# Rescheduling of the final layer-norm tail on the Pool queue, with a held expert scatter and a doubly looped overflow path

A Trainium2 kernel in Tile, reviewed for correctness before it was run.

## The reference

~~~python
import jax, jax.numpy as jnp
from jax import lax
import numpy as np
D_MODEL = 1024
BATCH = 1
SEQ = 512
DEPTH = 1
CHUNK = 64
HEAD_DIM = 64
N_HEADS_A = 8
N_HEADS_B = 8
WIDTH_A = N_HEADS_A * HEAD_DIM
WIDTH_B = N_HEADS_B * HEAD_DIM
LEFT_CHUNKS = 8
BAND = (LEFT_CHUNKS + 1) * CHUNK
MAX_REL = 128
N_REL = 2 * MAX_REL + 1
SB_BLOCK = 128
N_EXPERTS = 16
N_GROUPS = 4
EXPERTS_PER_GROUP = N_EXPERTS // N_GROUPS
TOP_K = 2
D_EXPERT = 512
ALPHA = (2 * DEPTH) ** 0.25
BETA_INIT = (8 * DEPTH) ** -0.25
LN_EPS = 1e-5
SPLIT_A = 3 * WIDTH_A
SPLIT_B = SPLIT_A + 3 * WIDTH_B
PROJ_COLS = SPLIT_B + 2 * D_MODEL
kernel_name = "hybrid_chunked_relpos_stickbreaking_grouped_moe_deepnorm"
def layer_norm(x, g, b):
    xf = x.astype(jnp.float32)
    mu = jnp.mean(xf, axis=-1, keepdims=True)
    var = jnp.mean(jnp.square(xf - mu), axis=-1, keepdims=True)
    return ((xf - mu) * lax.rsqrt(var + LN_EPS)).astype(x.dtype) * g + b
def chunked_relpos_attention(q, k, v, rel_bias):
    b, h, s, dh = q.shape
    n_chunks = s // CHUNK
    pad = LEFT_CHUNKS * CHUNK
    k_pad = jnp.pad(k, ((0, 0), (0, 0), (pad, 0), (0, 0)))
    v_pad = jnp.pad(v, ((0, 0), (0, 0), (pad, 0), (0, 0)))
    q_chunks = q.reshape(b, h, n_chunks, CHUNK, dh).transpose(2, 0, 1, 3, 4)
    qi = jnp.arange(CHUNK)[:, None]
    kj = jnp.arange(BAND)[None, :]
    dist = pad + qi - kj
    rel_idx = jnp.clip(dist, -MAX_REL, MAX_REL) + MAX_REL
    bias = rel_bias[:, rel_idx].astype(jnp.float32)
    scale = dh ** -0.5
    def one_chunk(args):
        c, qc = args
        start = c * CHUNK
        kb = lax.dynamic_slice_in_dim(k_pad, start, BAND, axis=2)
        vb = lax.dynamic_slice_in_dim(v_pad, start, BAND, axis=2)
        scores = jnp.einsum('bhqd,bhkd->bhqk', qc, kb).astype(jnp.float32) * scale + bias
        valid = (kj + start - pad) >= 0
        scores = jnp.where(valid[None, None], scores, -jnp.inf)
        p = jax.nn.softmax(scores, axis=-1).astype(v.dtype)
        return jnp.einsum('bhqk,bhkd->bhqd', p, vb)
    out = lax.map(one_chunk, (jnp.arange(n_chunks), q_chunks))
    return out.transpose(1, 2, 0, 3, 4).reshape(b, h, s, dh)
def stick_breaking_attention(q, k, v):
    b, h, s, dh = q.shape
    n_blocks = s // SB_BLOCK
    scale = dh ** -0.5
    q_blocks = q.reshape(b, h, n_blocks, SB_BLOCK, dh).transpose(2, 0, 1, 3, 4)
    key_pos = jnp.arange(s)
    def one_block(args):
        blk, qb = args
        q_pos = blk * SB_BLOCK + jnp.arange(SB_BLOCK)
        z = jnp.einsum('bhqd,bhkd->bhqk', qb, k).astype(jnp.float32) * scale
        before = (key_pos[None, :] < q_pos[:, None])[None, None]
        log_beta = jax.nn.log_sigmoid(z)
        log_keep = jnp.where(before, jax.nn.log_sigmoid(-z), 0.0)
        suffix = lax.cumsum(log_keep, axis=3, reverse=True) - log_keep
        a = jnp.where(before, jnp.exp(log_beta + suffix), 0.0).astype(v.dtype)
        return jnp.einsum('bhqk,bhkd->bhqd', a, v)
    out = lax.map(one_block, (jnp.arange(n_blocks), q_blocks))
    return out.transpose(1, 2, 0, 3, 4).reshape(b, h, s, dh)
def hybrid_mixer(x, w_in, rel_bias, w_up_a, w_up_b, w_out):
    b, s, _ = x.shape
    proj = x @ w_in
    qkv_a, qkv_b, gate_logits = jnp.split(proj, [SPLIT_A, SPLIT_B], axis=-1)
    def to_heads(t, n):
        return t.reshape(b, s, 3, n, HEAD_DIM).transpose(2, 0, 3, 1, 4)
    qa, ka, va = to_heads(qkv_a, N_HEADS_A)
    qb, kb, vb = to_heads(qkv_b, N_HEADS_B)
    ya = chunked_relpos_attention(qa, ka, va, rel_bias)
    yb = stick_breaking_attention(qb, kb, vb)
    ya = ya.transpose(0, 2, 1, 3).reshape(b, s, WIDTH_A) @ w_up_a
    yb = yb.transpose(0, 2, 1, 3).reshape(b, s, WIDTH_B) @ w_up_b
    gate_a, gate_b = jnp.split(jax.nn.sigmoid(gate_logits), 2, axis=-1)
    return (gate_a * ya + gate_b * yb) @ w_out
def grouped_top2_moe(x, w_router, b_router, w_gate, w_up, w_down):
    b, s, d = x.shape
    x2d = x.reshape(b * s, d)
    logits = x2d.astype(jnp.float32) @ w_router.astype(jnp.float32) + b_router.astype(jnp.float32)
    probs = jax.nn.softmax(logits, axis=-1)
    grouped = probs.reshape(-1, N_GROUPS, EXPERTS_PER_GROUP)
    group_idx = jnp.argmax(jnp.max(grouped, axis=-1), axis=-1)
    in_group = jnp.take_along_axis(grouped, group_idx[:, None, None], axis=1)[:, 0]
    top_w, top_i = lax.top_k(in_group, TOP_K)
    top_w = top_w / jnp.sum(top_w, axis=-1, keepdims=True)
    expert_id = group_idx[:, None] * EXPERTS_PER_GROUP + top_i
    combine = jnp.sum(jax.nn.one_hot(expert_id, N_EXPERTS, dtype=jnp.float32) * top_w[..., None], axis=1)
    combine = combine.astype(x.dtype)
    out = jnp.zeros_like(x2d)
    for e in range(N_EXPERTS):
        hdn = jax.nn.silu(x2d @ w_gate[e]) * (x2d @ w_up[e])
        out = out + combine[:, e:e + 1] * (hdn @ w_down[e])
    return out.reshape(b, s, d)
def setup_inputs(seed: int = 0) -> dict:
    key = jax.random.key(seed)
    ks = jax.random.split(key, 16)
    f32 = jnp.float32
    col_scale = np.ones((PROJ_COLS,), np.float32)
    col_scale[2 * WIDTH_A:3 * WIDTH_A] = BETA_INIT
    col_scale[SPLIT_A + 2 * WIDTH_B:SPLIT_B] = BETA_INIT
    x = jax.random.normal(ks[0], (BATCH, SEQ, D_MODEL), f32)
    w_in = jax.random.normal(ks[1], (DEPTH, D_MODEL, PROJ_COLS), f32) * D_MODEL ** -0.5 * jnp.asarray(col_scale)
    rel_bias = jax.random.normal(ks[2], (DEPTH, N_HEADS_A, N_REL), f32) * 0.1
    w_up_a = jax.random.normal(ks[3], (DEPTH, WIDTH_A, D_MODEL), f32) * WIDTH_A ** -0.5 * BETA_INIT
    w_up_b = jax.random.normal(ks[4], (DEPTH, WIDTH_B, D_MODEL), f32) * WIDTH_B ** -0.5 * BETA_INIT
    w_out = jax.random.normal(ks[5], (DEPTH, D_MODEL, D_MODEL), f32) * D_MODEL ** -0.5 * BETA_INIT
    ln1_g = 1.0 + 0.02 * jax.random.normal(ks[6], (DEPTH, D_MODEL), f32)
    ln1_b = 0.02 * jax.random.normal(ks[7], (DEPTH, D_MODEL), f32)
    w_router = jax.random.normal(ks[8], (D_MODEL, N_EXPERTS), f32) * D_MODEL ** -0.5
    b_router = 0.01 * jax.random.normal(ks[9], (N_EXPERTS,), f32)
    w_gate = jax.random.normal(ks[10], (DEPTH, N_EXPERTS, D_MODEL, D_EXPERT), f32) * D_MODEL ** -0.5 * BETA_INIT
    w_up = jax.random.normal(ks[11], (DEPTH, N_EXPERTS, D_MODEL, D_EXPERT), f32) * D_MODEL ** -0.5 * BETA_INIT
    w_down = jax.random.normal(ks[12], (DEPTH, N_EXPERTS, D_EXPERT, D_MODEL), f32) * D_EXPERT ** -0.5 * BETA_INIT
    ln2_g = 1.0 + 0.02 * jax.random.normal(ks[13], (DEPTH, D_MODEL), f32)
    ln2_b = 0.02 * jax.random.normal(ks[14], (DEPTH, D_MODEL), f32)
    return {"x": x, "w_in": w_in, "rel_bias": rel_bias, "w_up_a": w_up_a, "w_up_b": w_up_b,
            "w_out": w_out, "ln1_g": ln1_g, "ln1_b": ln1_b, "w_router": w_router,
            "b_router": b_router, "w_gate": w_gate, "w_up": w_up, "w_down": w_down,
            "ln2_g": ln2_g, "ln2_b": ln2_b}
def reference(x, w_in, rel_bias, w_up_a, w_up_b, w_out, ln1_g, ln1_b, w_router,
              b_router, w_gate, w_up, w_down, ln2_g, ln2_b):
    for l in range(DEPTH):
        mixed = hybrid_mixer(x, w_in[l], rel_bias[l], w_up_a[l], w_up_b[l], w_out[l])
        x = layer_norm(ALPHA * x + mixed, ln1_g[l], ln1_b[l])
        ffn = grouped_top2_moe(x, w_router, b_router, w_gate[l], w_up[l], w_down[l])
        x = layer_norm(ALPHA * x + ffn, ln2_g[l], ln2_b[l])
    return x
_drawn_inputs = setup_inputs
def setup_inputs(seed=0):
    import zlib
    import numpy as np
    out = dict(_drawn_inputs(seed))
    spreads = {}
    factors = {'rel_bias': 8.0, 'w_up_a': 4.006, 'b_router': 16.346, 'ln2_g': 7.529, 'ln2_b': 7.885}
    for name, (base, spread) in spreads.items():
        noise = np.random.default_rng([zlib.crc32(name.encode()), seed]).standard_normal(out[name].shape)
        drawn = base * np.exp(spread * noise) if base else spread * noise
        out[name] = __import__('jax').numpy.asarray(drawn.astype(out[name].dtype))
    for name, factor in factors.items():
        out[name] = (out[name] * factor).astype(out[name].dtype)
    return out
~~~

## The kernel before

This version passed the check below.

Parts that the change does not touch are left out, as marked.

~~~python
from contextlib import ExitStack
import concourse.bass as bass
import concourse.tile as tile
from concourse import mybir
from concourse._compat import with_exitstack
F32 = mybir.dt.float32
F32R = mybir.dt.float32r
BF = mybir.dt.bfloat16
I32 = mybir.dt.int32
AF = mybir.ActivationFunctionType
OP = mybir.AluOpType
AX = mybir.AxisListType
P = 128
S = 512
D = 1024
KT = D // P
NT = S // P
HD = 64
NE = 16
DE = 512
CAP = 128
NS = 3
NR = NE - NS
SMALL = 10
TWICE = NE - 3, NE - 1
FINAL = NE - 3
HS = 64
ALPHA = 2.0 ** 0.25
EPS = 1e-5
SCALE = HD ** -0.5
NEG = -1.0e30
BIG = 16384
TINY = 2.0 ** -126
NG = 8
NRAW = 24
GB = 1
NRAW3 = 11
AHEAD = 4
LOADC = 2, 0
GENERAL = 12, 3
SPX = 1
PLAIN0 = 4
RAW1 = 2
EARLY = 2
RING = 4
NXG = 2
LASTP = 180
WARM = 8
# ... lines 49 to 52 left out
def kernel_body(ctx: ExitStack, tc: tile.TileContext, xT, x, wq, wv, relr, wupa, wupb, wout,
                      ln1g, ln1b, wrt, brt, gbc, wg, wu, wd, ln2g, ln2b, out):
    nc = tc.nc
    PSUM = bass.MemoryType.PSUM
    def sb(name, bufs=1, side="left"):
        return tc.tile_pool(name=name, bufs=bufs, side=side, reuse_waits="tile")
    def ps(name):
        return tc.tile_pool(name=name, bufs=1, space=PSUM, reuse_waits="tile")
    const = ctx.enter_context(sb("const"))
    ring = ctx.enter_context(sb("ring"))
    dram = ctx.enter_context(tc.tile_pool(name="dram", bufs=1, space=bass.MemoryType.DRAM))
    ctx.enter_context(nc.allow_non_contiguous_dma(reason="row layouts"))
    x1d = dram.tile([S, D], F32, name="x1d")
    x1k = dram.tile([S, D], F32, name="x1k")
    jp = const.tile([P, P], I32, name="jp")
    nc.gpsimd.iota(jp, pattern=[[1, P]], base=0, channel_multiplier=-1)
    ident = const.tile([P, P], F32, name="ident")
    nc.vector.tensor_scalar(ident, jp, 0.0, None, op0=OP.is_equal)
    identb = const.tile([P, P], BF, name="identb")
    nc.vector.tensor_scalar(identb, jp, 0.0, None, op0=OP.is_equal)
    tri = const.tile([P, P], BF, name="tri")
    nc.vector.tensor_scalar(tri, jp, 0.0, None, op0=OP.is_gt)
    mhalf = const.tile([P, 1], F32, name="mhalf")
    nc.gpsimd.memset(mhalf, -0.5)
    ones = const.tile([P, P], BF, name="ones")
    nc.gpsimd.memset(ones, 1.0)
    slots = const.tile([P, P], F32, name="slots")
    nc.gpsimd.iota(slots, pattern=[[1, P]], base=1, channel_multiplier=0,
                   allow_small_or_imprecise_dtypes=True)
    c4 = const.tile([P, 4], F32, name="c4")
    nc.gpsimd.iota(c4, pattern=[[-1, 4]], base=4, channel_multiplier=0, allow_small_or_imprecise_dtypes=True)
    tie = const.tile([P, 4, 4], F32, name="tie")
    nc.gpsimd.iota(tie, pattern=[[-1, 4], [1, 4]], base=0, channel_multiplier=0, allow_small_or_imprecise_dtypes=True)
    nc.vector.tensor_scalar(tie, tie, 0.0, -TINY, op0=OP.is_lt, op1=OP.mult)
    tokf = const.tile([P, NT, NE], F32, name="tokf")
    nc.gpsimd.iota(tokf, pattern=[[P, NT], [0, NE]], base=BIG, channel_multiplier=1,
                   allow_small_or_imprecise_dtypes=True)
    part = const.tile([P, 1], BF, name="part")
    nc.gpsimd.iota(part, pattern=[[0, 1]], base=0, channel_multiplier=1, allow_small_or_imprecise_dtypes=True)
    aux = const.tile([P, NT], BF, name="aux")
    nc.gpsimd.iota(aux, pattern=[[P, NT]], base=-BIG, channel_multiplier=0,
                   allow_small_or_imprecise_dtypes=True)
    ordered, pe_order = [False], [False]
    def ko(ins):
        pe = pe_order[0] and ins.ins.engine == mybir.EngineType.PE
        return tc.keep_in_program_order(ins) if ordered[0] or pe else ins
    def split_hi(raw, eng="a"):
        hi = ring.tile([P, 1024], F32R, name="whi", bufs=RING)
        lo = ring.tile([P, 1024], F32R, name="wlo", bufs=RING)
# ... lines 102 to 112 left out
    def split_w(src):
        raw = raw1.tile([P, 1024], F32, name="raw", bufs=RAW1)
        nc.sync.dma_start(raw, src)
        return split(raw)
    def busy(o, n):
        for _ in range(n):
            ko(nc.tensor.matmul(o.rearrange("p (k f) -> p k f", k=4), ones, ones[:, None, :].to_broadcast([P, 4, P]),
                                start=True, stop=True))
    def mm3(o, ahi, alo, bhi, blo, start, stop):
# ... lines 122 to 135 left out
    sbmask = at.tile([P, P], BF, name="sbmask")
    nc.vector.tensor_scalar(sbmask, jp, 0.0, NEG, op0=OP.is_ge, op1=OP.mult)
    xhi = xpool.tile([P, KT, S], F32R, name="xhi")
    xlo = xpool.tile([P, KT, S], F32R, name="xlo")
    VT = []
    OH = [opool.tile([P, 4, S], F32R, name=f"ohi{b}") for b in range(2)]
    OL = [opool.tile([P, 4, S], F32R, name=f"olo{b}") for b in range(2)]
    def load_x(c, first):
        raw = at.tile([P, 1024], F32, name="xr", bufs=2)
        if c == 0:
            w = raw1.tile([P, 1024], F32, name="raw", bufs=RAW1)
            hi = ring.tile([P, 1024], F32R, name="whi", bufs=RING)
            lo = ring.tile([P, 1024], F32R, name="wlo", bufs=RING)
# ... lines 149 to 151 left out
        for k, cs in enumerate(parts):
            n = 2 // len(parts)
            nc.sync.dma_start(raw[:, cs].rearrange("p (k t) -> p k t", k=n),
                              xT[(2 * c + k) * P:(2 * c + k + n) * P].rearrange("(k p) t -> p k t", p=P))
# ... lines 156 to 165 left out
    def values(b):
        VT.append(at.tile([P, NT, 512], F32, name=f"v{b}"))
        acc = [aps.tile([P, 512], F32, name="s" if i < 2 else "tp", bufs=2) for i in range(NT)]
# ... lines 169 to 179 left out
    def project(col, done, psum=None):
        st = {}
        def step(kt):
            if kt == 0:
                st["w"] = split_w(wq[col])
                st["o"] = psum() if psum else aps.tile([P, S], F32, name="pj", bufs=3)
# ... lines 186 to 191 left out
    def qk_proj(b, pr):
        heads = [[], []]
        sgn = -SCALE if b == 0 else SCALE
        def q_done(pq):
            for h in range(2):
                hs = slice(h * HD, (h + 1) * HD)
                q = at.tile([P, S], F32R, name="q", bufs=4)
# ... lines 199 to 202 left out
        def k_done(pk):
            for h in range(2):
                hs = slice(h * HD, (h + 1) * HD)
                k1 = at.tile([P, S], F32R, name="k1", bufs=4)
                k2 = at.tile([P, S], F32R, name="k2", bufs=4)
# ... lines 208 to 214 left out
    def scores(hd, i, mask):
# ... lines 216 to 218 left out
        s = aps.tile([P, S], F32, name="s", bufs=2)
# ... lines 220 to 225 left out
    class Head:
# ... lines 227 to 231 left out
        def softmax(self, i):
            if i == 0:
                self.tb = at.tile([P, S], F32, name="bt", bufs=2)
# ... lines 235 to 237 left out
                self.st = at.tile([P, 3, NT], F32, name="st", bufs=2)
# ... lines 239 to 241 left out
            l = at.tile([P, S - P * (1 - i % 2)], F32, name=f"l{i % 2}")
            nc.vector.tensor_tensor_reduce(l[:, :n], s[:, :n], self.tb[:, S - n:], scale=1.0, scalar=-NEG,
                                           op0=OP.add, op1=OP.min, accum_out=st[:, 0, i:i + 1])
            p = at.tile([P, n], F32, name=f"p{i}", bufs=2 if i else 1)
# ... lines 246 to 250 left out
        def sticks(self, i):
            n = (i + 1) * P
            s = scores(self.hd, i, True)
            kp = at.tile([P, S - P * (1 - i % 2)], F32, name=f"l{i % 2}")
            nc.scalar.activation(kp[:, :n], s[:, :n], AF.Sigmoid, scale=-1.0)
            bt = at.tile([P, S], F32, name="bt", bufs=2)
            nc.scalar.activation(bt[:, :n], s[:, :n], AF.Sigmoid)
            g = at.tile([P, S - P * (1 - i % 2)], F32, name=f"g{i % 2}")
            nc.vector.tensor_tensor_scan(g[:, :n][:, ::-1], kp[:, :n][:, ::-1], kp[:, :n][:, ::-1],
                                         1.0, op0=OP.mult, op1=OP.bypass)
            p = at.tile([P, n], F32, name=f"p{i}", bufs=2 if i else 1)
# ... lines 262 to 264 left out
        def T(self, u):
            if u == 0:
                self.pT = at.tile([P, 1280], F32, name="pT", bufs=3)
            tp = aps.tile([P, S], F32, name="tp", bufs=2)
# ... lines 269 to 288 left out
    for n in range(NG):
        c, b = divmod(n, 2)
        early[c, b] = gpool.tile([P, S], F32, name=f"ge{n}")
# ... lines 292 to 298 left out
    busy(aps.tile([P, S], F32, name="pv", bufs=1), WARM)
# ... lines 300 to 305 left out
    def products(pi):
        b, pr = pairs[pi]
        pv = aps.tile([P, S], F32, name="pv", bufs=1)
        off = 0
        for j in range(NT):
            n = S - j * P
            for h in range(2):
                H = heads_[2 * pi + h]
# ... lines 314 to 320 left out
    for k in range(2 * len(pairs)):
# ... lines 322 to 326 left out
        H = Head(b, pr, k % 2, heads[k % 2])
        if k % 2 == 0:
            nxt = None
            if k // 2 + 1 < len(pairs):
                Q, K, nxt = qk_proj(*pairs[k // 2 + 1])
                F = [Q, K]
            else:
                F = [queue, queue]
# ... lines 335 to 376 left out
    xn = [raw3.tile([P, D], F32, name=f"raw{NRAW + 8 + i}") for i in range(NT)]
    lnw = x1p.tile([P, 2, D], F32, name="lnw")
    nc.scalar.dma_start(lnw[:, 0], ln1g.to_broadcast([P, D]))
    nc.scalar.dma_start(lnw[:, 1], ln1b.to_broadcast([P, D]))
    wr = mp.tile([P, KT, NE], F32, name="wr")
    nc.scalar.dma_start(wr, wrt.rearrange("(k p) e -> p k e", p=P))
    gb = mp.tile([P, 2, KT], F32, name="gb")
    nc.scalar.dma_start(gb, gbc)
    onesf = mp.tile([P, P], F32, name="onesf")
    nc.gpsimd.memset(onesf, 1.0)
    br = mp.tile([1, NE], F32, name="br")
    nc.scalar.dma_start(br, brt)
    wrb = mp.tile([P, KT, NE], F32, name="wrb")
# ... lines 390 to 393 left out
    MH, ML = ([raw3.tile([P, KT, P], F32R, name=f"raw{NRAW + 2 * i + n}") for i in range(NT)] for n in range(2))
    rsum = mp.tile([P, 2, NE], F32, name="rsum")
# ... lines 396 to 398 left out
    pgb = mps.tile([P, 2, NE], F32, name="tx")
    nc.tensor.matmul(pgb, onesf, rsum, start=True, stop=True)
    gbw = mp.tile([P, 2, NE], F32, name="gbw")
    nc.vector.tensor_copy(gbw, pgb)
    wo = []
    for c2 in range(KT // 2):
        gates = {}
        for c in (2 * c2, 2 * c2 + 1):
            for b in range(2):
                if (c, b) in early:
                    g = early[c, b]
                else:
                    g = gpool.tile([P, S], F32, name=f"ge{(2 * c + b) % NG}")
                    run(gate(c, b, g, lambda: mps.tile([P, S], F32, name="a", bufs=3)))
                gates[c, b] = g
        for b, wup in enumerate((wupa, wupb)):
            hi, lo = split_w(wup[c2])
            for c in (2 * c2, 2 * c2 + 1):
                g = gates[c, b]
                pu = mps.tile([P, S], F32, name="a", bufs=3)
# ... lines 419 to 436 left out
    for n in [0, 1, 2, 3, 20, 21, 22, 23, 4, 5, 6, 7, 8, 9, 10, 11, 12, 13, 14, 15, 16, 17, 18, 19]:
        rawp.tile([P, 1024], F32, name=f"raw{n}")
    xgb = [keep.tile([P, D], F32, name=f"xg{j}") for j in range(NXG)]
# ... lines 440 to 451 left out
    def place(n, dt=F32):
        return (rawp if n < NRAW else raw3).tile([P, 1024], dt, name=f"raw{n}")
    def big(dt=F32):
        n = slot(nbig[0])
        nbig[0] += 1
        return place(n, dt)
    def load2(src):
        raw = big()
        nc.sync.dma_start(raw, src)
# ... lines 461 to 473 left out
    issued, known = [0], {}
    def chunk(e, src, c):
        if e < NS:
            return src[e, c]
# ... lines 478 to 507 left out
    po = [mps.tile([P, 512], F32, name="o", bufs=4) for _ in range(NT)]
# ... lines 509 to 516 left out
    stt = [mp.tile([P, 2, 6], F32, name=f"lnst{i}") for i in range(NT)]
# ... lines 518 to 526 left out
    def small(name, dt=F32):
        return mp.tile([P, NT, NE], dt, name=name)
    lofs = small("lofs")
    lg = keep.tile([P, NT, NE], F32, name="lg")
    mb = keep.tile([P, NT, NE], BF, name="mb")
    pos = keep.tile([P, NT, NE], F32, name="pos")
    vmax = keep.tile([P, NT], F32, name="vmax")
    rs = keep.tile([P, NT], F32, name="rs")
    idx = keep.tile([P, NE], I32, name="idx")
    lp = mps.tile([P, 2, NT, NE], F32, name="tx")
# ... lines 537 to 540 left out
    def router_t(i, hf):
        tp = mps.tile([P, 512], F32, name="a", bufs=3)
# ... lines 543 to 545 left out
        xt = xts[i, hf] = mp.tile([P, 512], F32, name=f"g{hf}", bufs=GB)
# ... lines 547 to 555 left out
    def norm_stats(i):
        mv = mp.tile([P, 4], F32, name="lnmv", bufs=4)
# ... lines 558 to 576 left out
    pp = mps.tile([P, NT, NE], F32, name="o", bufs=4)
    def route(i):
# ... lines 579 to 581 left out
        gm, en, og, d, c, rk = (mp.tile([P] + sh, F32, name=n) for n, sh in (
            ("gm", [4]), ("en", [4]), ("og", [4]), ("d", [4, 4, 4]), ("c", [4, 4, 4]), ("rk", [4, 4])))
        kk = mp.tile([P, 1], F32, name="kk")
# ... lines 585 to 602 left out
    def slot_onehot(e):
        oh = (ep if e == 2 else keep).tile([P, NT, P], BF, name="hl" if e == 2 else f"oh{e % 2}")
        n = HS if e >= SMALL and e not in TWICE else P
        of = slots
        if e in TWICE:
            of = ep.tile([P, 512], F32, name="gl1")[:, :P]
# ... lines 609 to 621 left out
    def slot_tables(a, b, name="th"):
        pi = eps_.tile([P, b - a, 5], F32, name=name)
# ... lines 624 to 628 left out
        rows = keep.tile([P, b - a, 1], F32, name="rows")
        ko(nc.vector.tensor_reduce(rows[:m], pi[:m, :, 3:5], axis=AX.X, op=OP.add))
        ko(nc.vector.tensor_scalar(idx[:m, a:b], rows[:m, :, 0], float(BIG), None, op0=OP.add))
        ko(nc.vector.tensor_reduce(wsl[:m, a:b], pi[:m, :, 0:3], axis=AX.X, op=OP.add))
    lateoh = {}
    p2 = {}
    def out_proj(i, a, b):
        ts = slice(i * P, (i + 1) * P)
        if a == 0:
            p2[i] = mps.tile([P, 512], F32, name="o", bufs=4)
# ... lines 639 to 647 left out
    for i in range(NT):
# ... lines 649 to 669 left out
        if i == NT - 1:
            pre.append(next_w(hi=True))
            split_lo(*pre[0], "v")
        out_proj(i, 5, 7)
# ... lines 674 to 682 left out
        if i == 2:
            ohf = mp.tile([P, NT, P], F32, name="g0", bufs=GB)
# ... lines 685 to 689 left out
        if i:
            store(x1k, i - 1)
            store(x1d, i - 1)
    xps = [mps.tile([P, 512], F32, name="o", bufs=4) for _ in range(2)]
    picks = [(i, kt) for i in range(NT) for kt in range(KT)]
    def pick(n):
        for _ in range(n):
            i, kt = picks.pop(0)
            ko(nc.tensor.matmul(xps[kt // 4][:, kt % 4 * P:(kt % 4 + 1) * P], xn[i][:, kt * P:(kt + 1) * P], ohf[:, i],
                                start=i == 0 and kt % 4 == 0, stop=i == NT - 1 and kt % 4 == 3))
    pick(4)
    router_t(3, 1)
# ... lines 702 to 715 left out
    for hs in (h0, h1):
        store(x1k, 3, hs)
    store(x1d, 3)
    pr = keep.tile([P, NT, NE], F32, name="pr")
    ko(nc.vector.tensor_tensor(pr, lg, bc(vmax, NE), op=OP.subtract))
    ko(nc.vector.tensor_tensor(pr, pr, bc(rs, NE), op=OP.mult))
    wet = keep.tile([P, NE, NT], F32, name="wet")
    wp = keep.tile([P, NT, NE, 5], BF, name="wp")
    nc.gpsimd.tensor_copy(wp[:, :, :, 3], part[:, None, :].to_broadcast([P, NT, NE]))
    nc.gpsimd.tensor_copy(wp[:, :, :, 4], bc(aux, NE))
    wsl = keep.tile([P, NE], F32, name="wsl")
    sm = keep.tile([P, NT, 1], F32, name="sm")
    def token_weights():
        wt = wet.rearrange("p e t -> p t e")
        for k, out in enumerate((pr, wt)):
            ko(nc.vector.tensor_reduce(sm, pr, axis=AX.X, op=OP.add))
            ko(nc.vector.reciprocal(sm, sm))
            ko(nc.vector.scalar_tensor_tensor(out, pr, (1.0, 1.0 / ALPHA)[k], sm.to_broadcast([P, NT, NE]),
                                              op0=OP.mult, op1=OP.mult))
            if k == 0:
# ... lines 736 to 742 left out
    pc = mps.tile([P, NE], F32, name="a", bufs=3)
    for i in range(NT):
        ko(nc.tensor.matmul(pc, ones, mb[:, i], start=i == 0, stop=i == NT - 1))
    cnt = keep.tile([P, NE], F32, name="cnt")
    cm = keep.tile([P, 1], F32, name="cm")
    bump = keep.tile([P, NE], F32, name="bump")
    nc.gpsimd.memset(bump, 0.0)
    eid = keep.tile([P, NR], I32, name="eid")
    pick(15)
    def gather(e):
        m = HS if e >= SMALL else P
        ko(nc.gpsimd.indirect_dma_start(
            out=xgb[e % NXG][:m], out_offset=None, in_=x1k,
            in_offset=bass.IndirectOffsetOnAxis(ap=idx[:m, e:e + 1], axis=0),
            bounds_check=S - 1, oob_is_err=False))
    xgt = {}
    xfirst = [place(NRAW + 8 + n, (F32R, F32)[n]).rearrange("p (k t) -> p k t", k=KT) for n in range(2)]
    for hf in range(2):
        xgt[0, hf] = [xfirst[hf][:, 4 * n:4 * n + 4] for n in range(2)]
    def split_first(hf, part):
        gh, gl = xgt[0, hf]
        t3_ = xps[hf].rearrange("p (k t) -> p k t", k=4)
        if hf == 1:
            ko(nc.scalar.activation(gh, t3_, AF.Copy))
        elif part == 0:
            ko(nc.scalar.activation(gh, t3_, AF.Copy))
        else:
            ko(nc.vector.tensor_tensor(gl, t3_, gh.bitcast(F32), op=OP.subtract))
    pre.append(next_w(hi=True))
    ko(nc.scalar.activation(pr, pr, AF.Exp))
    pre.append(next_w(hi=True))
    split_first(0, 0)
    pre.append(next_w(hi=True))
    split_first(1, 0)
    split_lo(*pre[1])
# ... lines 778 to 782 left out
    e_m.close()
    ep = ctx.enter_context(sb("ep"))
    eps_ = ctx.enter_context(ps("eps"))
    xtp = {}
    NN = NR * NR
    pb = ep.tile([P, 512], F32, name="gh1")[:, :NN].rearrange("p (a b) -> p a b", a=NR)
    rank = ep.tile([P, NR], F32, name="rank")
    eidf = ep.tile([P, NR], F32, name="eidf")
    posr = ep.tile([P, NT, NR], F32, name="posr")
    wer = ep.tile([P, NT, NR], F32, name="wer")
    cu = ep.tile([P, NR], F32, name="cu")
    def square():
        return ep.tile([P, D], F32, name="y")[:, :NN].rearrange("p (a b) -> p a b", a=NR)
    def ranks():
        ko(nc.vector.scalar_tensor_tensor(cu, slots[:, :NR], -1.0 / NE, cnt[:, NS:], op0=OP.mult, op1=OP.add))
        d = square()
        ko(nc.vector.tensor_tensor(d, cu[:, None, :].to_broadcast([P, NR, NR]), cu[:, :, None].to_broadcast([P, NR, NR]),
                                   op=OP.is_ge))
        ko(nc.vector.tensor_reduce(rank, d, axis=AX.X, op=OP.add))
        ko(nc.vector.tensor_tensor(pb, rank[:, None, :].to_broadcast([P, NR, NR]),
                                   slots[:, :NR, None].to_broadcast([P, NR, NR]), op=OP.is_equal))
        d = square()
        ko(nc.vector.tensor_tensor(d, pb, slots[:, None, NS - 1:NE - 1].to_broadcast([P, NR, NR]), op=OP.mult))
        ko(nc.vector.tensor_reduce(eidf, d, axis=AX.X, op=OP.add))
        ko(nc.vector.tensor_copy(eid, eidf))
    def by_rank(out, src):
        d = ep.tile([P, D], F32, name="y")[:, :NT * NN].rearrange("p (i a b) -> p i a b", i=NT, a=NR)
        ko(nc.vector.tensor_tensor(d, src[:, :, None, NS:].to_broadcast([P, NT, NR, NR]),
                                   pb[:, None].to_broadcast([P, NT, NR, NR]), op=OP.mult))
        ko(nc.vector.tensor_reduce(out, d, axis=AX.X, op=OP.add))
    def largest():
        ko(nc.vector.tensor_scalar(bump[:, NS:], rank, SMALL - NS + 0.5, float(CAP - HS), op0=OP.is_gt, op1=OP.mult))
        ko(nc.vector.tensor_tensor_reduce(cnt, cnt, bump, scale=1.0, scalar=0.0, op0=OP.add, op1=OP.max, accum_out=cm))
    def transpose_x(e, hf):
        xg = xgb[e % NXG]
        if e >= SMALL:
            if hf == 0:
                tp = xtp[e, hf] = eps_.tile([P, KT, HS], F32, name="tx")
# ... lines 821 to 823 left out
        tp = xtp[e, hf] = eps_.tile([P, 512], F32, name="tx")
# ... lines 825 to 827 left out
    def split_x(e, hf):
        if e >= SMALL:
            if hf == 0:
                xt = xgt[e] = ep.tile([P, KT, HS], F32, name=f"gh{e % 2}")
                tp = xtp.pop((e, 0))
                ko(nc.scalar.activation(xt[:, :4], tp[:, :4], AF.Copy))
                ko(nc.vector.tensor_copy(xt[:, 4:], tp[:, 4:]))
            return
        gh, gl = xgt[e, hf] = [ep.tile([P, 4, P], F32R, name=f"{n}{hf}") for n in ("gh", "gl")]
        t3_ = xtp.pop((e, hf)).rearrange("p (k t) -> p k t", k=4)
        ko(nc.scalar.activation(gh, t3_, AF.Copy))
        ko(nc.vector.tensor_tensor(gl, t3_, gh.bitcast(F32), op=OP.subtract))
    def weights():
        return pre.pop(0)[-2:]
    def ahead(**kw):
        if splits and len(pre) < RING - 1:
            pre.append(next_w(**kw))
    def down(e, hh, hl):
        py = [eps_.tile([P, 512], F32, name=f"py{j}") for j in range(2)]
# ... lines 847 to 849 left out
        for c in range(4):
            if e + 2 < NE and c in (0, 2):
                transpose_x(e + 2, c // 2)
                if c == 0:
# ... lines 854 to 858 left out
        y = ep.tile([P, D], F32, name="y")
        for hf in range(2):
            ko(nc.scalar.activation(y[:, hf * 512:(hf + 1) * 512], py[hf], AF.Copy))
        scatter(e, y)
    def scatter(e, y):
        m = HS if e >= SMALL else P
        ko(nc.gpsimd.indirect_dma_start(
            out=x1d, out_offset=bass.IndirectOffsetOnAxis(ap=idx[:m, e:e + 1], axis=0),
            in_=y[:m], in_offset=None, bounds_check=S - 1, oob_is_err=False, compute_op=OP.add))
    def down_small(e, ht):
        py = eps_.tile([P, 512], F32, name="pu", bufs=2)
        for c in range(4):
            if e + 2 < NE and c == 0:
                transpose_x(e + 2, 0)
                split_x(e + 2, 0)
# ... lines 874 to 876 left out
                                    start=c == 0, stop=c == 3))
        if e >= NE - 2:
            return py
        y = ep.tile([P, D], F32, name="y")
        ko(nc.scalar.activation(y[:HS, :512], py[:HS], AF.Copy))
        ko(nc.vector.tensor_copy(y[:HS, 512:], py[HS:]))
        scatter(e, y)
    def general(most):
        def at_(n, shape=None, dt=F32):
            t = ring.tile([P, 1024], dt, name="wlo" if n in (2, 3) else "whi", bufs=RING)
            return t if shape is None else t[:, :shape[0] * shape[1]].rearrange("p (k t) -> p k t", k=shape[0])
        with tc.If(most > CAP):
            ov = at_(0)[:, :NT * NE].rearrange("p (i e) -> p i e", i=NT)
            nc.vector.tensor_tensor(ov, pos, bump[:, None].to_broadcast([P, NT, NE]), op=OP.add)
            nc.vector.tensor_scalar(ov, ov, float(CAP), -float(BIG), op0=OP.is_gt, op1=OP.mult)
            nc.vector.tensor_tensor(ov, ov, tokf, op=OP.add)
            oi = at_(1, dt=I32)[:, :NT * NE].rearrange("p (e i) -> p e i", e=NE)
            nc.vector.tensor_copy(oi.rearrange("p e t -> p t e"), ov)
            oid = dram.tile([P, NE, NT], I32, name="oid")
            nc.gpsimd.dma_start(oid, oi)
            wed = dram.tile([P, NE, NT], F32, name="wed")
            nc.gpsimd.dma_start(wed, wet)
            with tc.For_i(0, NE, 1) as ei:
                oe = ep.tile([P, 1, NT], I32, name="oe")
                nc.gpsimd.dma_start(oe, oid[:, bass.ds(ei, 1)])
                we = ep.tile([P, 1, NT], F32, name="we")
                nc.gpsimd.dma_start(we, wed[:, bass.ds(ei, 1)])
                for i in range(NT):
                    xi = at_(0)
                    nc.gpsimd.dma_start(xi, x1k[i * P:(i + 1) * P])
                    gx = at_(1, (KT, P))
                    for hf in range(2):
                        tp = eps_.tile([P, 512], F32, name="tx")
                        for k in range(4):
                            kt = 4 * hf + k
                            nc.tensor.transpose(tp[:, k * P:(k + 1) * P], xi[:, kt * P:(kt + 1) * P], ident)
                        nc.vector.tensor_copy(gx[:, 4 * hf:4 * hf + 4], tp.rearrange("p (k t) -> p k t", k=4))
                    gu = [eps_.tile([P, DE], F32, name=f"py{j}") for j in range(2)]
                    for w, src in enumerate((wg, wu)):
                        for c in range(4):
                            wt = at_(2 + c % 2, (2, DE))
                            nc.gpsimd.dma_start(wt, src[bass.ds(ei, 1), c].rearrange(
                                "o p (k f) -> p (o k) f", k=2))
                            for k in range(2):
# ... lines 921 to 925 left out
                    tp = eps_.tile([P, 512], F32, name="tx")
# ... lines 927 to 931 left out
                    for hf in range(2):
                        yp = eps_.tile([P, 512], F32, name="th")
                        for c in range(2):
                            wt = at_(2 + c % 2, (2, 512))
                            nc.gpsimd.dma_start(wt, wd[bass.ds(ei, 1), 2 * c:2 * c + 2, :,
                                                       hf * 512:(hf + 1) * 512].rearrange(
                                                           "o k p f -> p (o k) f"))
                            for k in range(2):
                                nc.tensor.matmul(yp, ht[:, 2 * c + k], wt[:, k],
                                                 start=c + k == 0, stop=c + k == 2)
                        nc.scalar.activation(y[:, hf * 512:(hf + 1) * 512], yp, AF.Copy,
                                             scale=we[:, 0, i:i + 1])
                    nc.gpsimd.indirect_dma_start(
                        out=x1d, out_offset=bass.IndirectOffsetOnAxis(ap=oe[:, 0, i:i + 1], axis=0),
                        in_=y, in_offset=None, bounds_check=S - 1, oob_is_err=False,
                        compute_op=OP.add)
    def hidden_t(h):
        tp = eps_.tile([P, 512], F32, name="th")
        for k in range(4):
            ko(nc.tensor.transpose(tp[:, k * P:(k + 1) * P], h[:, k * P:(k + 1) * P], ident))
        hh = ep.tile([P, 4, P], F32R, name="hh")
        hl = ep.tile([P, 4, P], F32R, name="hl")
# ... lines 954 to 957 left out
    def hidden_small(h):
        tp = eps_.tile([P, 4, HS], F32, name="th")
        for k in range(4):
            ko(nc.tensor.transpose(tp[:, k], h[:HS, k * P:(k + 1) * P], ident[:HS, :HS]))
        ht = ep.tile([P, 4, HS], F32, name="hl")
        ko(nc.scalar.activation(ht[:, :2], tp[:, :2], AF.Copy))
        ko(nc.vector.tensor_copy(ht[:, 2:], tp[:, 2:]))
        return ht
    def spare(name, dt=F32):
        return ring.tile([P, D], dt, name=name, bufs=RING)
    lnw2, base, ids, again, rstd2 = [], [], {}, {}, {}
    def final_loads():
        for src in (ln2g, ln2b):
            lnw2.append(spare("whi"))
            ko(nc.scalar.dma_start(lnw2[-1], src.to_broadcast([P, D])))
        for i in range(NT):
            base.append(spare(("whi", "wlo")[i // 2]))
            ko(nc.scalar.dma_start(base[i], x1d[i * P:(i + 1) * P]))
    def pair_rows(e):
        ids[e] = ep.tile([P, 1], I32, name="ids", bufs=2)
        ko(nc.vector.tensor_copy(ids[e][:HS], idx[:HS, e:e + 1]))
        ko(nc.vector.tensor_copy(ids[e][HS:], idx[HS:, e + 1:e + 2]))
        again[e] = big()
        ko(nc.gpsimd.indirect_dma_start(
            out=again[e], out_offset=None, in_=x1d, in_offset=bass.IndirectOffsetOnAxis(ap=ids[e], axis=0),
            bounds_check=S - 1, oob_is_err=False))
    def norm2_stats(key, halves):
        st = ep.tile([P, 2, 6], F32, name="st")
        mv = rstd2[key] = ep.tile([P, 4], F32, name="mv", bufs=2)
        for hf in range(2):
            ko(nc.vector.bn_stats(st[:, hf], halves[hf]))
        ko(nc.vector.bn_aggr(mv[:, 0:2], st.rearrange("p a b -> p (a b)")))
        ko(nc.vector.tensor_scalar(mv[:, 1:2], mv[:, 1:2], EPS / ALPHA ** 2, None, op0=OP.add))
        ko(nc.gpsimd.tensor_tensor(mv[:, 2:3], mv[:, 1:2], mhalf, op=OP.pow))
    def norm2_apply(key, o, src, ws):
        mv = rstd2[key]
        for k, (i, v, w) in enumerate(zip(src, ws, ws)):
            ko(nc.vector.scalar_tensor_tensor(o[:, v], i, mv[:, 0:1], lnw2[0][:, w], op0=OP.subtract, op1=OP.mult))
        for v in ws:
            ko(nc.vector.scalar_tensor_tensor(o[:, v], o[:, v], mv[:, 2:3], lnw2[1][:, v], op0=OP.mult, op1=OP.add))
    halves = [slice(0, 512), slice(512, D)]
    def norm2_tile(i, part):
        if part == 0:
            norm2_stats(i, [base[i][:, v] for v in halves])
        else:
            norm2_apply(i, base[i], [base[i]], [slice(0, D)])
            ko(nc.sync.dma_start(out[i * P:(i + 1) * P], base[i]))
    def scatter_out(e, o):
        ko(nc.gpsimd.indirect_dma_start(
            out=out, out_offset=bass.IndirectOffsetOnAxis(ap=ids[e], axis=0),
            in_=o, in_offset=None, bounds_check=S - 1, oob_is_err=False))
    def norm2_pair(e, part):
        if part == 0:
            norm2_stats("p", [again[e][:, v] for v in halves])
        else:
            norm2_apply("p", again[e], [again[e]], [slice(0, D)])
            scatter_out(e, again[e])
    def same_tokens(e):
        gid = ep.tile([P, 1], F32, name="gid")
        ko(nc.vector.tensor_copy(gid, ids[e]))
        diag = spare("wlo")[:, :P]
        ko(nc.vector.tensor_scalar(diag, ident, gid, None, op0=OP.mult))
        rows = eps_.tile([P, P], F32, name="py0")
        onesf = ep.tile([P, 512], F32, name="gl0")[:, :P]
        nc.gpsimd.memset(onesf, 1.0)
        ko(nc.tensor.matmul(rows, onesf, diag, start=True, stop=True))
        same = spare("wlo")[:, :P]
        ko(nc.vector.tensor_scalar(same, rows, gid, None, op0=OP.is_equal))
        return same
    pz = []
    def copy_last(e, py):
        es = slice(0, HS) if e == NE - 2 else slice(HS, P)
        ko(nc.scalar.activation(ylast[es, :512], py[:HS], AF.Copy))
        ko(nc.vector.tensor_copy(ylast[es, 512:], py[HS:]))
    def finish_hidden(e, h):
        return hidden_t(h) if e < SMALL else (hidden_small(h),)
    for e in range(NE):
        few, last = e >= SMALL, e == NE - 1
        if few:
            pgu = [eps_.tile([P, DE], F32, name="pg", bufs=2)]
        else:
            pgu = [eps_.tile([P, DE], F32, name=n, bufs=2) for n in ("pg", "pu")]
        for c in range(8):
            if c == SPX and e:
                split_x(e, 1)
            if c == 2 and e:
                hid = finish_hidden(e - 1, h)
            if e == 0 and c in (5, 7):
                transpose_x(1, c // 2 - 2)
                if c == 5:
                    split_x(1, 0)
            if c == AHEAD and e:
                py = (down if e <= SMALL else down_small)(e - 1, *hid)
                if last:
                    ylast = big()
                    copy_last(e - 1, py)
                if e == NE - 2:
                    pair_rows(NE - 4)
                    pair_rows(NE - 2)
            if e == 0 and c == 4:
                lateoh[1] = oh1
                slot_tables(0, 3)
                gather(2)
            if e == 1 and c == 1:
                slot_tables(3, 4)
            if c == 6 and e and e + 3 < NE:
                slot_tables(e + 3, e + 4)
            if few:
                if c % 2 == 0:
                    wgc = next_plain()
                else:
                    wuc = next_plain()
                    for k in range(2):
                        ws = slice(k * 512, (k + 1) * 512)
                        kt = c // 2 * 2 + k
                        for o, w in ((slice(HS, P), wgc), (slice(0, HS), wuc)):
                            ko(nc.tensor.matmul(pgu[0][o], xgt[e][:, kt], w[:, ws], start=kt == 0, stop=kt == KT - 1))
            elif e == 0 and c >= PLAIN0:
                w = next_plain()
                for k in range(2):
# ... lines 1078 to 1087 left out
            if e == 0 and c == 0:
                pi = eps_.tile([P, 1], F32, name="th")
# ... lines 1090 to 1095 left out
                token_weights()
            if e == 0 and c == 1:
                weight_parts(wet.rearrange("p e t -> p t e")[:, :, :NS], slice(0, NS))
                lateoh[0] = slot_onehot(0)
                lateoh[2] = slot_onehot(2)
            if e == 0 and c == 3:
                by_rank(posr, pos)
            if e == 0 and c == 5:
                lateoh[3] = slot_onehot(3)
                by_rank(wer, wet.rearrange("p e t -> p t e"))
            if e == 0 and c == 6:
                weight_parts(wer, slice(NS, NE))
            if e == 1 and c == 6:
                largest()
                ci = keep.tile([P, 1], I32, name="ci")
                ko(nc.vector.tensor_copy(ci, cm))
            if c == 7:
                h = ep.tile([P, DE], F32, name="hh")
# ... lines 1114 to 1122 left out
            if (e, c) == LOADC:
                most = nc.values_load(ci[0:1, 0:1], min_val=0, max_val=S + CAP)
            if c == 3 and e and e + 3 < NE:
                lateoh[e + 3] = slot_onehot(e + 3)
            if c == 3 and e and e + 2 < NE:
                gather(e + 2)
            if (e, c) == GENERAL:
                ordered[0] = False
                general(most)
                ordered[0] = True
            if (e, c) == (FINAL, 2):
                final_loads()
            for k in range(2 * NT):
                if (e, c) == (FINAL + (5 + 2 * k) // 8, (5 + 2 * k) % 8):
                    norm2_tile(k // 2, k % 2)
            if last and c == 5:
                norm2_pair(NE - 4, 0)
                same = same_tokens(NE - 2)
                for hf in range(2):
                    pz.append(eps_.tile([P, 512], F32, name=f"py{hf}"))
                    ko(nc.tensor.matmul(pz[hf], ident, again[NE - 2][:, halves[hf]], start=True, stop=False))
            if last and c == 6:
                norm2_pair(NE - 4, 1)
    busy(eps_.tile([P, 512], F32, name="tx"), WARM3)
    hid = finish_hidden(NE - 1, h)
    busy(eps_.tile([P, 512], F32, name="tx"), WARM4)
    copy_last(NE - 1, down_small(NE - 1, *hid))
    for hf in range(2):
        ko(nc.tensor.matmul(pz[hf], same, ylast[:, halves[hf]], start=False, stop=True))
    norm2_stats("z", pz)
    norm2_apply("z", again[NE - 2], pz, halves)
    scatter_out(NE - 2, again[NE - 2])
def kernel(x, w_in, rel_bias, w_up_a, w_up_b, w_out, ln1_g, ln1_b, w_router, b_router,
           w_gate, w_up, w_down, ln2_g, ln2_b):
    import numpy as np
    import concourse.bacc as bacc
    from concourse.bass_utils import run_bass_kernel_spmd
    c = np.ascontiguousarray
# ... lines 1161 to 1172 left out
    host = {
        "xT": c(x2.T), "x": c(x2), "wq": wq, "wv": wv, "relr": relr, "wupa": up(w_up_a),
        "wupb": up(w_up_b), "wout": wo, "ln1g": c(ln1_g), "ln1b": c(ln1_b), "wrt": c(w_router),
        "brt": c(b_router.reshape(1, NE)),
        "gbc": c(np.stack([ln1_g.reshape(KT, P).T, ln1_b.reshape(KT, P).T], axis=1)), "wg": pairs(w_gate[0]), "wu": pairs(w_up[0]),
        "wd": c(w_down[0]).reshape(NE, 4, P, D),
        "ln2g": c(ln2_g), "ln2b": c(ln2_b),
    }
    nc = bacc.Bacc("TRN2", target_bir_lowering=False, num_devices=1)
    arrays, args = {}, []
    for name, a in host.items():
        arrays[f"in_{name}_dram"] = a
        args.append(nc.dram_tensor(f"in_{name}_dram", a.shape, mybir.dt.from_np(a.dtype),
                                   kind="ExternalInput").ap())
    args.append(nc.dram_tensor("out_0_dram", (S, D), F32, kind="ExternalOutput").ap())
    with tile.TileContext(nc, schedule_with_timeline_sim=True) as tc:
        kernel_body(tc, *args)
    r = run_bass_kernel_spmd(nc, [arrays], core_ids=[0])
    return r.results[0]["out_0_dram"].reshape(1, S, D)
~~~

## The change

The tail of the kernel is respread. The second layer norm of the four token tiles follows an explicit table, `NORM2`, its parameters and base rows are loaded earlier from the Pool queue, and expert 12's accumulate into `x1d` is held back. The gathers for the last two expert pairs, their normalisation and the duplicate-token matrix move to slots where their inputs should already be there. The rarely taken overflow path gets a runtime loop over token tiles instead of four unrolled copies, so it emits less code. Small SBUF tiles are merged (`cu` into `eidf`, one `mv2` for all statistics) to pay for the longer lifetimes.

~~~diff
--- before.py
+++ after.py
@@ -23,8 +23,10 @@
 NR = NE - NS
 SMALL = 10
 TWICE = NE - 3, NE - 1
 FINAL = NE - 3
+NORM2 = ((13, 7), 0, 0), ((14, 0), 0, 1), ((14, 1), 1, 0), ((14, 2), 2, 0), ((14, 3), 3, 0), ((14, 4), 1, 1), ((14, 5), 2, 1), \
+    ((14, 7), 3, 1)
 HS = 64
 ALPHA = 2.0 ** 0.25
 EPS = 1e-5
 SCALE = HD ** -0.5
@@ -789,9 +791,9 @@
     rank = ep.tile([P, NR], F32, name="rank")
     eidf = ep.tile([P, NR], F32, name="eidf")
     posr = ep.tile([P, NT, NR], F32, name="posr")
     wer = ep.tile([P, NT, NR], F32, name="wer")
-    cu = ep.tile([P, NR], F32, name="cu")
+    cu = eidf
     def square():
         return ep.tile([P, D], F32, name="y")[:, :NN].rearrange("p (a b) -> p a b", a=NR)
     def ranks():
         ko(nc.vector.scalar_tensor_tensor(cu, slots[:, :NR], -1.0 / NE, cnt[:, NS:], op0=OP.mult, op1=OP.add))
@@ -879,9 +881,12 @@
             return py
         y = ep.tile([P, D], F32, name="y")
         ko(nc.scalar.activation(y[:HS, :512], py[:HS], AF.Copy))
         ko(nc.vector.tensor_copy(y[:HS, 512:], py[HS:]))
-        scatter(e, y)
+        if e == FINAL - 1:
+            held.append((e, y))
+        else:
+            scatter(e, y)
     def general(most):
         def at_(n, shape=None, dt=F32):
             t = ring.tile([P, 1024], dt, name="wlo" if n in (2, 3) else "whi", bufs=RING)
             return t if shape is None else t[:, :shape[0] * shape[1]].rearrange("p (k t) -> p k t", k=shape[0])
@@ -895,16 +900,18 @@
             oid = dram.tile([P, NE, NT], I32, name="oid")
             nc.gpsimd.dma_start(oid, oi)
             wed = dram.tile([P, NE, NT], F32, name="wed")
             nc.gpsimd.dma_start(wed, wet)
+            oid = oid.rearrange("p e t -> p (e t)")
+            wed = wed.rearrange("p e t -> p (e t)")
             with tc.For_i(0, NE, 1) as ei:
-                oe = ep.tile([P, 1, NT], I32, name="oe")
-                nc.gpsimd.dma_start(oe, oid[:, bass.ds(ei, 1)])
-                we = ep.tile([P, 1, NT], F32, name="we")
-                nc.gpsimd.dma_start(we, wed[:, bass.ds(ei, 1)])
-                for i in range(NT):
+                with tc.For_i(0, NT, 1) as ti:
+                    oe = ep.tile([P, 1], I32, name="oe")
+                    nc.gpsimd.dma_start(oe, oid[:, bass.ds(ei * NT + ti, 1)])
+                    we = ep.tile([P, 1], F32, name="we")
+                    nc.gpsimd.dma_start(we, wed[:, bass.ds(ei * NT + ti, 1)])
                     xi = at_(0)
-                    nc.gpsimd.dma_start(xi, x1k[i * P:(i + 1) * P])
+                    nc.gpsimd.dma_start(xi, x1k[bass.ds(ti * P, P)])
                     gx = at_(1, (KT, P))
                     for hf in range(2):
                         tp = eps_.tile([P, 512], F32, name="tx")
                         for k in range(4):
@@ -939,11 +946,11 @@
                             for k in range(2):
                                 nc.tensor.matmul(yp, ht[:, 2 * c + k], wt[:, k],
                                                  start=c + k == 0, stop=c + k == 2)
                         nc.scalar.activation(y[:, hf * 512:(hf + 1) * 512], yp, AF.Copy,
-                                             scale=we[:, 0, i:i + 1])
+                                             scale=we)
                     nc.gpsimd.indirect_dma_start(
-                        out=x1d, out_offset=bass.IndirectOffsetOnAxis(ap=oe[:, 0, i:i + 1], axis=0),
+                        out=x1d, out_offset=bass.IndirectOffsetOnAxis(ap=oe, axis=0),
                         in_=y, in_offset=None, bounds_check=S - 1, oob_is_err=False,
                         compute_op=OP.add)
     def hidden_t(h):
         tp = eps_.tile([P, 512], F32, name="th")
@@ -966,25 +973,23 @@
     def spare(name, dt=F32):
         return ring.tile([P, D], dt, name=name, bufs=RING)
     lnw2, base, ids, again, rstd2 = [], [], {}, {}, {}
     def final_loads():
-        for src in (ln2g, ln2b):
-            lnw2.append(spare("whi"))
-            ko(nc.scalar.dma_start(lnw2[-1], src.to_broadcast([P, D])))
         for i in range(NT):
             base.append(spare(("whi", "wlo")[i // 2]))
-            ko(nc.scalar.dma_start(base[i], x1d[i * P:(i + 1) * P]))
+            ko(nc.gpsimd.dma_start(base[i], x1d[i * P:(i + 1) * P]))
     def pair_rows(e):
         ids[e] = ep.tile([P, 1], I32, name="ids", bufs=2)
         ko(nc.vector.tensor_copy(ids[e][:HS], idx[:HS, e:e + 1]))
         ko(nc.vector.tensor_copy(ids[e][HS:], idx[HS:, e + 1:e + 2]))
         again[e] = big()
         ko(nc.gpsimd.indirect_dma_start(
             out=again[e], out_offset=None, in_=x1d, in_offset=bass.IndirectOffsetOnAxis(ap=ids[e], axis=0),
             bounds_check=S - 1, oob_is_err=False))
+    mv2 = ep.tile([P, NT + 2, 3], F32, name="mv")
     def norm2_stats(key, halves):
         st = ep.tile([P, 2, 6], F32, name="st")
-        mv = rstd2[key] = ep.tile([P, 4], F32, name="mv", bufs=2)
+        mv = rstd2[key] = mv2[:, len(rstd2)]
         for hf in range(2):
             ko(nc.vector.bn_stats(st[:, hf], halves[hf]))
         ko(nc.vector.bn_aggr(mv[:, 0:2], st.rearrange("p a b -> p (a b)")))
         ko(nc.vector.tensor_scalar(mv[:, 1:2], mv[:, 1:2], EPS / ALPHA ** 2, None, op0=OP.add))
@@ -1023,9 +1028,9 @@
         ko(nc.tensor.matmul(rows, onesf, diag, start=True, stop=True))
         same = spare("wlo")[:, :P]
         ko(nc.vector.tensor_scalar(same, rows, gid, None, op0=OP.is_equal))
         return same
-    pz = []
+    pz, held = [], []
     def copy_last(e, py):
         es = slice(0, HS) if e == NE - 2 else slice(HS, P)
         ko(nc.scalar.activation(ylast[es, :512], py[:HS], AF.Copy))
         ko(nc.vector.tensor_copy(ylast[es, 512:], py[HS:]))
@@ -1050,11 +1055,8 @@
                 py = (down if e <= SMALL else down_small)(e - 1, *hid)
                 if last:
                     ylast = big()
                     copy_last(e - 1, py)
-                if e == NE - 2:
-                    pair_rows(NE - 4)
-                    pair_rows(NE - 2)
             if e == 0 and c == 4:
                 lateoh[1] = oh1
                 slot_tables(0, 3)
                 gather(2)
@@ -1129,20 +1131,30 @@
             if (e, c) == GENERAL:
                 ordered[0] = False
                 general(most)
                 ordered[0] = True
-            if (e, c) == (FINAL, 2):
+            if (e, c) == (FINAL - 1, 4):
+                for src in (ln2g, ln2b):
+                    lnw2.append(spare("whi"))
+                    ko(nc.gpsimd.dma_start(lnw2[-1], src.to_broadcast([P, D])))
+            if (e, c) == (FINAL, 1):
                 final_loads()
-            for k in range(2 * NT):
-                if (e, c) == (FINAL + (5 + 2 * k) // 8, (5 + 2 * k) % 8):
-                    norm2_tile(k // 2, k % 2)
-            if last and c == 5:
+            for at_c, i, part in NORM2:
+                if (e, c) == at_c:
+                    norm2_tile(i, part)
+            if (e, c) == (FINAL + 1, 3):
+                scatter(*held.pop())
+            if e == NE - 2 and c == 6:
+                pair_rows(NE - 4)
+                pair_rows(NE - 2)
+            if last and c == 1:
                 norm2_pair(NE - 4, 0)
+            if last and c == 4:
                 same = same_tokens(NE - 2)
                 for hf in range(2):
                     pz.append(eps_.tile([P, 512], F32, name=f"py{hf}"))
                     ko(nc.tensor.matmul(pz[hf], ident, again[NE - 2][:, halves[hf]], start=True, stop=False))
-            if last and c == 6:
+            if last and c == 3:
                 norm2_pair(NE - 4, 1)
     busy(eps_.tile([P, 512], F32, name="tx"), WARM3)
     hid = finish_hidden(NE - 1, h)
     busy(eps_.tile([P, 512], F32, name="tx"), WARM4)
~~~

## The check

The check is the build for the chip, then a run in the instruction-level simulator with its race detector on. The run must end, and the outputs must be finite and agree with the reference within bounds. The ways it can end:

A. it passes
B. a data race: two accesses to the same memory (SBUF, PSUM or DRAM) that nothing orders, a PSUM bank conflict among them
C. a semaphore race: a wait that different increments can meet, or an increment or clear that is not ordered with a wait and can change what the wait sees
D. deadlock or hang: instructions wait on each other for ever, whether the build finds the cycle, the simulator stops, or the run times out
E. NaN or inf turns up in an output or on the way
F. wrong values: finite, but they differ from the reference by more than the check allows
G. a read of memory that was never written or still holds another tile's data, or an access out of bounds
H. the build refuses the kernel: no space, an operand or instruction that the hardware rules do not allow, or a check of the builder such as low-precision accumulation
I. the chip stops the program with an error

## The review, before the run

**`x1d` order.** This is the main risk.
- `down_small(11)` scatters at (12,4), and `final_loads` reads `x1d` at (13,1), so the base rows contain experts 0 to 11.
- `scatter(*held.pop())` adds expert 12 at (14,3), expert 13 follows at (14,4), and `pair_rows` gathers at (14,6). The gathered rows contain experts 0 to 13, as before.
- `x1d` is a DRAM tile, so Tile tracks each read and write. All these accesses are now on Pool and under `ko`.

**Held `y`.** The tag `y` has one buffer. Expert 12's `y` is written at (13,4) and read by the scatter at (14,3). The next `y` is expert 13's, at (14,4), later in program order, so its writer waits for the scatter and no cycle forms. `general` takes its tiles at (12,3), and `square`/`by_rank` run at e = 0. Only `e == FINAL - 1` appends to `held`, and it is popped once.

**Ring slots, four per tag.** `whi` gets two `lnw2` at (12,4) and `base[0..1]` at (13,1), which makes 4. `wlo` gets `base[2..3]`, `diag` and `same`, which makes 4. `lnw2` comes after `general` at (12,3), so the overflow path still has all slots. Experts from `SMALL` on use plain weights and no split tiles.

**`big()` slots.** `again` moves from (14,4) to (14,6). About 20 weight chunks remain to be consumed at (14,4), against roughly 35 slots, so the loads are probably all issued by then. The slots `again` takes were last used by chunks consumed long before. The extra delay can only help.

**Statistics.** `mv2[:, len(rstd2)]` evaluates the length before the key is inserted. The keys 0, 1, 2, 3, "p" and "z" give indices 0 to 5, within `NT + 2` = 6. Columns 0:2 and then 2:3 are written before use. Three tiles now have live statistics at once, which the old two buffers could not hold. In `NORM2`, each part 0 precedes its part 1.

**`cu = eidf`.** `cu` is last read by the `is_ge` in `ranks`, before the reduce that writes `eidf`. Both are on Vector and tracked.

**SBUF.** `cu` (52 bytes) goes, and two 16-byte `mv` buffers become one of 72 bytes. With 32-byte padding that is 128 before and 96 after.

**Output order.** The last dense write to `out` is at (14,7). `scatter_out` for pair 12 is at (15,3) and pair 14 comes at the end. The old version relied on the same tracking of `out`.

**PSUM.** `rows` and `pz[0]` share `py0`, and `rows` is released by the compare that makes `same`. `pz` stays open in `py0`/`py1` while c = 5 to 7 write `pg`. The tags `pg`×2, `pu`×2, `py0`, `py1`, `tx` and `th` fill 8 banks. Opening `pz` one step earlier meets no other user of these tags.

**Pool queue.** The order is base loads, gather(15), the powers, scatters 12 and 13, then the pair gathers. Each waits only for earlier work. Expert 15's transpose at (14,4) follows its gather at (13,3).

**Python names.** `for at_c, i, part in NORM2` rebinds `part`, which is also the constant partition-index tile. Its visible use fills `wp` before the expert loop. A hidden use at (0,0) would still run before the first rebinding, because the table loop stands later in the body. A helper that read `part` later would break, but none is visible.

**Overflow path.** This deserves the least trust: a `For_i` inside a `For_i` inside an `If`, with `bass.ds(ei * NT + ti, 1)`. The maximum index is 15·4 + 3 = 63 of 64, and `ti * P` reaches 384, plus 128 gives 512. The merge `p e t -> p (e t)` is contiguous. `oe` and `we` are `[P, 1]`, and whole tiles already serve as offsets (`ids[e]`) and scalars (`gid`). Nested dynamic loops cost registers, but the body now holds fewer dynamic DMAs than the unrolled one.

Chances: A 86%, B 3%, C 1%, D 3%, E 0.5%, F 2%, G 1%, H 3%, I 0.5%.

Forecast: A.

## The result

The version passed the check. It also gave the right result on a Trainium2 chip.

## An earlier try

An earlier version of this change deadlocked:

~~~text
DeadlockException: Deadlock detected!
Tile mv_6315 (needed by I-6318, InstBNStatsAggregate from kernel.py::993) is waiting for a slot of tag 'mv' (without tag= or offset=, a tile's tag is its name) of pool 'ep' (bufs=2); all of that tag's slots are held by mv_6289, mv_6304.
If the tiles on a line above must be live at the same time, raise bufs= for their tag or give some of them another tag.
  line 1199, in kernel: with tile.TileContext(nc, schedule_with_timeline_sim=True) as tc:
~~~

From that version to this one:

~~~diff
--- before.py
+++ after.py
@@ -786,19 +786,19 @@
     ep = ctx.enter_context(sb("ep"))
     eps_ = ctx.enter_context(ps("eps"))
     xtp = {}
     NN = NR * NR
     pb = ep.tile([P, 512], F32, name="gh1")[:, :NN].rearrange("p (a b) -> p a b", a=NR)
     rank = ep.tile([P, NR], F32, name="rank")
     eidf = ep.tile([P, NR], F32, name="eidf")
     posr = ep.tile([P, NT, NR], F32, name="posr")
     wer = ep.tile([P, NT, NR], F32, name="wer")
-    cu = ep.tile([P, NR], F32, name="cu")
+    cu = eidf
     def square():
         return ep.tile([P, D], F32, name="y")[:, :NN].rearrange("p (a b) -> p a b", a=NR)
     def ranks():
         ko(nc.vector.scalar_tensor_tensor(cu, slots[:, :NR], -1.0 / NE, cnt[:, NS:], op0=OP.mult, op1=OP.add))
         d = square()
         ko(nc.vector.tensor_tensor(d, cu[:, None, :].to_broadcast([P, NR, NR]), cu[:, :, None].to_broadcast([P, NR, NR]),
                                    op=OP.is_ge))
         ko(nc.vector.tensor_reduce(rank, d, axis=AX.X, op=OP.add))
         ko(nc.vector.tensor_tensor(pb, rank[:, None, :].to_broadcast([P, NR, NR]),
@@ -979,21 +979,22 @@
             ko(nc.gpsimd.dma_start(base[i], x1d[i * P:(i + 1) * P]))
     def pair_rows(e):
         ids[e] = ep.tile([P, 1], I32, name="ids", bufs=2)
         ko(nc.vector.tensor_copy(ids[e][:HS], idx[:HS, e:e + 1]))
         ko(nc.vector.tensor_copy(ids[e][HS:], idx[HS:, e + 1:e + 2]))
         again[e] = big()
         ko(nc.gpsimd.indirect_dma_start(
             out=again[e], out_offset=None, in_=x1d, in_offset=bass.IndirectOffsetOnAxis(ap=ids[e], axis=0),
             bounds_check=S - 1, oob_is_err=False))
+    mv2 = ep.tile([P, NT + 2, 3], F32, name="mv")
     def norm2_stats(key, halves):
         st = ep.tile([P, 2, 6], F32, name="st")
-        mv = rstd2[key] = ep.tile([P, 4], F32, name="mv", bufs=2)
+        mv = rstd2[key] = mv2[:, len(rstd2)]
         for hf in range(2):
             ko(nc.vector.bn_stats(st[:, hf], halves[hf]))
         ko(nc.vector.bn_aggr(mv[:, 0:2], st.rearrange("p a b -> p (a b)")))
         ko(nc.vector.tensor_scalar(mv[:, 1:2], mv[:, 1:2], EPS / ALPHA ** 2, None, op0=OP.add))
         ko(nc.gpsimd.tensor_tensor(mv[:, 2:3], mv[:, 1:2], mhalf, op=OP.pow))
     def norm2_apply(key, o, src, ws):
         mv = rstd2[key]
         for k, (i, v, w) in enumerate(zip(src, ws, ws)):
             ko(nc.vector.scalar_tensor_tensor(o[:, v], i, mv[:, 0:1], lnw2[0][:, w], op0=OP.subtract, op1=OP.mult))
~~~

## Which parts matter

Each of these was run through the same check:

- the change without its part at lines 899 to 945 (from `with tc.For_i(0, NE, 1) as ei:`) of the kernel before: passed the check
- the change without its part at lines 970 to 986 (from `for src in (ln2g, ln2b):`) of the kernel before: deadlocked ("DeadlockException: Deadlock detected! / Tile mv_6318 (needed by I-6321, InstBNStatsAggregate from kernel.py::996) is waiting for a slot of tag 'mv' (without tag= or offset=, a tile's tag is its name) of pool 'ep' (bufs=2); all of that tag's slots are held by mv_6292, mv_6307. / If the tiles on a line above must be live at the same time, raise bufs= for their tag or give some of them another tag.")
- the change without its part at lines 1133 to 1144 (from `if (e, c) == (FINAL, 2):`) of the kernel before: was refused by the build ("IndexError: list index out of range /   line 1191, in kernel: kernel_body(tc, *args) /   line 1139, in kernel_body: norm2_tile(k // 2, k % 2)")

## Why

**Statistics tiles: the place that decided.** `NORM2` takes the statistics of tile 0 at (13,7) and applies them at (14,0). It then takes statistics of tiles 1, 2 and 3 at (14,1), (14,2) and (14,3), and applies tile 1 only at (14,4). Three results are therefore live after (14,3).

The earlier try had the same table with `mv = rstd2[key] = ep.tile([P, 4], F32, name="mv", bufs=2)`. By this count the two holders are tiles 1 and 2, and the waiter is tile 3's `bn_aggr`, the first write of its `mv`. The report names the same instruction type.

Tile 1's slot comes free only after `norm2_apply` reads `mv`. That read stands later in code on the same engine, and `ko` keeps it behind the waiter, so neither can go first. Leaving out the part at 970 to 986, which restores the two-buffer tile and the old loads in `final_loads`, gives the same report with other ids.

`mv2 = ep.tile([P, NT + 2, 3], F32, name="mv")` removes the slot question: one tile, one region per key. `len(rstd2)` is evaluated before the key is stored, so keys 0 to 3, "p" and "z" take indices 0 to 5 of 6. Columns 0 to 2 are all that is used.

**Where the norm weights load.** The loads now stand at `(FINAL - 1, 4)`, and the first apply is at (14,0). With the part at 1133 to 1144 left out, nothing fills `lnw2`, since `final_loads` no longer does. The build stops at `norm2_tile(k // 2, k % 2)` with `IndexError: list index out of range`. An index of the empty `lnw2` fits, though the failing frame is not printed.

**`x1d`.** In code order:
- expert 11 scatters at (12,4);
- `final_loads` reads at (13,1);
- the held scatter of expert 12 runs at (14,3);
- expert 13 scatters at (14,4);
- `pair_rows` gathers at (14,6).

`x1d` is a DRAM tile, so the framework tracks its accesses and sets the waits between writers and readers and between two writers. Being on one queue would not be enough: the Trainium skill's "DMA: Bandwidth & Descriptors" says that two DMAs on one engine are not ordered without a completion wait, and that writes landing inside an accumulate are lost.

**Held `y`.** The tag has one buffer. Expert 12's tile is written at (13,4) and read by the scatter at (14,3), and expert 13's tile is first written at (14,4). The margin is one step. Popping `held` after (14,4) would put expert 12's scatter behind expert 13's on Pool, while expert 13's `y` waited for expert 12's slot. That would be a cycle (not run).

**Ring slots.** `whi` holds two `lnw2` and two `base` at once, exactly `RING = 4`, from (13,1) until the store of tile 0 at (14,0). `wlo` takes two `base`, and then `diag` and `same` at (15,4), after the stores of those two in the code. One more `whi` tile first written between (13,1) and (14,0) would have to wait for a slot (not run).

**`cu = eidf`.** The `is_ge` that reads `cu` stands before the `tensor_reduce` that writes `eidf`, both on Vector under `ko`. Whether the saved bytes were needed is not settled: no run keeps a separate `cu` beside `mv2`.

**`out`.** The dense stores end at (14,7). The pair scatters follow at (15,3) and after the loop. Previously the last dense store was at (15,3) and the first scatter at (15,6). The race detector found nothing unordered.

**Overflow path.** The change also passes without its part at 899 to 945, so the inner `For_i` is not needed to pass it. Its largest index is 15·4 + 3 = 63 of 64. Whether `most > CAP` was true in any run is not shown.

## On a chip

The version also gave the right result on a Trainium2 chip, so for the path that was taken there is little left open. Neither result shows whether the `tc.If(most > CAP)` branch ran, and nothing shown settles that. On the chip the accumulating scatters rest on completion waits and not on queue order, by the Trainium skill's "DMA: Bandwidth & Descriptors".

## The review in hindsight

The forecast was right. The step that decided it was the count under "Statistics": "Three tiles now have live statistics at once, which the old two buffers could not hold." That is the deadlock of the earlier try, found from `NORM2` and the old `bufs=2`, with `mv2` recognised as its cure. The `y` step also worked out the order of scatter and next writer correctly.

Two places stay open or rest on precedent. The overflow path was named as deserving the least trust; the runs with and without its new loop both pass, but nothing shows that the branch ran, so that caution is not settled. The tight places by count were `mv` in the earlier try, `y` and the full `whi` tag. The output order was closed only by "The old version relied on the same tracking of `out`", which is precedent. Comparing the steps adds that the code order is kept and that the gap between the last dense store and the first pair scatter went from three steps to four, but a gap by itself orders nothing.

## What to carry to other kernels

When work is moved to other steps of a software schedule, write down for every tag when each tile is first written and last read, and count how many are live at once. Where program order is forced, a tile beyond `bufs` whose slot is freed only by a later instruction on the same engine deadlocks the build, as the two-buffer `mv` did. A block that is moved also takes its side effects with it, so check that every list it filled is filled before its first reader. For accumulating DMAs into one DRAM buffer, look for a completion wait and do not count on a shared queue.
